# A change to a kernel

A Trainium2 kernel in raw Bass for eight cores. Each change is traced through the code before it is run; then its result is given, and at the end why.

## The inputs

From the reference program:

~~~python
D_MODEL = 1024
BATCH = 16
SEQ = 2048
DEPTH = 2
N_MIXERS = 2
GRID_W = 64
RMS_EPS = 1e-6
GN_EPS = 1e-6
ROPE_THETA = 10000.0
RET_HEADS = 4
RET_QK_DIM = D_MODEL // RET_HEADS
RET_V_DIM = 2 * RET_QK_DIM
RET_CHUNK = 128
RET_QK_W = RET_HEADS * RET_QK_DIM
RET_V_W = RET_HEADS * RET_V_DIM
RET_IN_W = 2 * RET_QK_W + 2 * RET_V_W
ATTN_HEAD_DIM = 128
ATTN_Q_HEADS = D_MODEL // ATTN_HEAD_DIM
ATTN_KV_HEADS = 2
ATTN_GROUP = ATTN_Q_HEADS // ATTN_KV_HEADS
ATTN_IN_W = (ATTN_Q_HEADS + 2 * ATTN_KV_HEADS) * ATTN_HEAD_DIM
Q_BLOCK = 128
D_FF = 4 * D_MODEL
N_RET_LAYERS = (DEPTH + 1) // 2
N_ATTN_LAYERS = DEPTH // 2
kernel_name = "hybrid_retention_gqa_axial_encoder"
def setup_inputs(seed: int = 0) -> dict:
    key = jax.random.key(seed)
    ks = jax.random.split(key, 16)
    f32 = jnp.float32
    def w(k, shape, fan_in):
        return jax.random.normal(k, shape, f32) * (fan_in ** -0.5)
    def gain(k, shape):
        return 1.0 + 0.05 * jax.random.normal(k, shape, f32)
    base = jnp.log(-jnp.log(1.0 - 2.0 ** (-5.0 - jnp.arange(RET_HEADS, dtype=f32))))
    return {
        "x": jax.random.normal(ks[0], (BATCH, SEQ, D_MODEL), f32),
        "norm_mix": gain(ks[1], (DEPTH, D_MODEL)),
        "norm_mlp": gain(ks[2], (DEPTH, D_MODEL)),
        "mlp_w1": w(ks[3], (DEPTH, D_MODEL, D_FF), D_MODEL),
        "mlp_w2": w(ks[4], (DEPTH, D_FF, D_MODEL), D_FF),
        "ret_w_in": w(ks[5], (N_RET_LAYERS, D_MODEL, RET_IN_W), D_MODEL),
        "ret_w_out": w(ks[6], (N_RET_LAYERS, RET_V_W, D_MODEL), RET_V_W),
        "ret_decay_fwd": base[None, :] + 0.05 * jax.random.normal(ks[7], (N_RET_LAYERS, RET_HEADS), f32),
        "ret_decay_bwd": base[None, :] + 0.05 * jax.random.normal(ks[8], (N_RET_LAYERS, RET_HEADS), f32),
        "attn_w_in": w(ks[9], (N_ATTN_LAYERS, D_MODEL, ATTN_IN_W), D_MODEL),
        "attn_w_out": w(ks[10], (N_ATTN_LAYERS, D_MODEL, D_MODEL), D_MODEL),
        "attn_q_norm": gain(ks[11], (N_ATTN_LAYERS, ATTN_HEAD_DIM)),
        "attn_k_norm": gain(ks[12], (N_ATTN_LAYERS, ATTN_HEAD_DIM)),
        "final_norm": gain(ks[13], (D_MODEL,)),
    }
~~~

## The kernel

This version passes the check below. Parts that the changes do not touch are left out, as marked.

~~~python
import contextlib
import numpy as np
import concourse.bass as bass
import concourse.mybir as mybir
from concourse.bass_utils import run_bass_kernel_spmd
F32 = mybir.dt.float32
BF16 = mybir.dt.bfloat16
AF = mybir.ActivationFunctionType
ALU = mybir.AluOpType
AX = mybir.AxisListType
NCORES = 8
D = 1024
SEQ = 2048
NSEQ = 2
KB = 1024
NCT = 2 * 256 + 256 + 256 + 4 + 128
NRING = 6
R0 = 64 * KB
# ... lines 19 to 25 stand in the diff
    return q + o
# ... lines 27 to 47 left out
def build():
    nc = bass.Bass("TRN2", target_bir_lowering=False)
    def din(name, shape):
        return nc.dram_tensor(name, list(shape), F32, kind="ExternalInput").ap()
# ... lines 52 to 67 left out
    yg_d = nc.dram_tensor("yg_scr", [SEQ, 2048], BF16, kind="Internal").ap()
    xn_d = nc.dram_tensor("xn_scr", [SEQ, D], BF16, kind="Internal").ap()
    at_d = nc.dram_tensor("at_scr", [SEQ, 512], F32, kind="Internal").ap()
    with contextlib.ExitStack() as es:
        def zone(name, nbytes):
            return es.enter_context(nc.sbuf_tensor("sb_" + name, [128, nbytes // 4], F32))
# ... lines 74 to 80 left out
        ps = es.enter_context(nc.psum_tensor("psall", [128, 8, 512], F32))
# ... lines 82 to 93 left out
        def M(off, dims, dt):
            return view(Mz, off, dims, dt)
        X = M(0, [16, D], F32)
        uT = view(uTz, 0, [8, SEQ], BF16)
        U = view(Uz, 0, [2, D], BF16)
# ... lines 99 to 101 left out
        ident = view(stz, 0, [128], BF16)
# ... lines 103 to 132 left out
        XIB = [M(55 * KB, [2, 256], F32), M(59 * KB, [2, 256], F32)]
        qT = M(R0, [2, SEQ], BF16)
        kT = M(R0 + 8 * KB, [2, SEQ], BF16)
        vR = M(R0 + 16 * KB, [16, 512], BF16)
        TF = [M(R0 + (32 + 2 * i) * KB, [512], F32) for i in range(7)]
# ... lines 138 to 143 stand in the diff
        CSA = M(R0 + 37 * KB, [2, 8, 64], F32)
        TQA = [M(R0 + 41 * KB, [2, 2, 2, 128], F32), view(Uz, 0, [2, 2, 2, 128], F32)]
        XS = M(R0 + 36 * KB, [2, D], F32)
        UX = M(R0 + 44 * KB, [D], BF16)
        kTa = M(R0, [2, SEQ], BF16)
# ... lines 149 to 152 left out
        ON = M(R0 + 30 * KB, [2, 4, 128], BF16)
# ... lines 154 to 156 left out
        KR = M(R0 + 45312, [2, 2, 2, 128], BF16)
# ... lines 158 to 164 left out
        def P(b):
            return ps[:, b, :]
        def P2(b):
            return ps[:, b:b + 2, :].rearrange("p a b -> p (a b)")
        def Pb(b):
            return ps[:, b, :].bitcast(BF16)
        def sem(name):
            return es.enter_context(nc.semaphore(name))
        p_tr, p_v, p_qk, p_kt, p_sb, p_sf, p_sc, p_y, p_g, p_o, p_h, p_w2, p_kv, p_q, p_s, p_av, p_op = [
            sem("p_" + n) for n in "tr v qk kt sb sf sc y g o h w2 kv q s av op".split()]
        a_rs, a_v, a_kz, a_yn, a_sg, a_gr, a_relu, a_exp, a_kv, a_qsq, a_krs, a_qrs, a_hc, a_lg, a_x, a_lo = [
# ... lines 176 to 179 left out
        g_rope, g_qx, g_yg, g_h, g_k, g_kr, g_q, g_qr, g_at = [
# ... lines 181 to 184 left out
        m_ring = [sem("m_ring%d" % i) for i in range(NRING)]
        m_ringb = [sem("m_ringb%d" % i) for i in range(NRING)]
        m_g = [sem("m_g%d" % i) for i in range(2)]
        m_xs = [sem("m_xs%d" % i) for i in range(8)]
        m_xl = [sem("m_xl%d" % i) for i in range(8)]
        m_out = [sem("m_out%d" % i) for i in range(8)]
        m_yg = [sem("m_yg%d" % i) for i in range(4)]
# ... lines 192 to 203 stand in the diff
        for i, ld in enumerate(loads):
# ... lines 205 to 218 left out
        def n_add(s, k, c):
            return 144 * s + 16 * k + c
        def n_u(s, k, c):
            return 48 * s + 16 * k + c
# ... lines 223 to 228 left out
        def u_ready(e, s, k, c):
            e.wait_ge(m_tu[c % 2], 16 * (n_u(s, k, c) // 2 + 1))
# ... lines 231 to 240 left out
        tile_step = {(u[0], u[1]): unit_step[i] for i, u in enumerate(units) if u[2] == 1}
        def rot_b(c):
            return Bq[c % 2 if c < Q_FIRST else 0]
# ... lines 244 to 250 stand in the diff
                    return e.matmul(out, w, x, start=start, stop=stop, skip_group_check=True)
                return e.matmul(out, w, x, start=start, stop=stop)
            def first_transposes(c):
                b = c % 4
                e.wait_ge(d_u, c + 1)
# ... lines 256 to 299 left out
            def k_transposes(hh, b):
                bk = 6 + b % 2
# ... lines 302 to 347 left out
            def gate(hh, b, i, w):
                c = 2 * b + i
                if c < 2:
                    e.wait_ge(d_rope, 2 * (8 * hh + 7))
                elif c == 2:
                    e.wait_ge(a_kz, 8 * hh + 7)
                else:
                    e.wait_ge(d_gt, 16 * hh + (1 if c == 4 else c - 1))
                for k in range(8):
                    ins = mm(P(bank_gate(c)), uT[:, k, c * 128:(c + 1) * 128], w[:, k, :], k == 0, k == 7)
                ins.then_inc(p_g, 1)
# ... lines 359 to 385 left out
            def retention_head(s, h):
# ... lines 387 to 415 left out
                for b in range(8):
                    if b != 1:
                        gate(hh, b, 0, w)
                    if b == 0:
# ... lines 420 to 426 stand in the diff
                        gate(hh, 1, 0, w)
# ... lines 428 to 440 stand in the diff
                    elif c == 1:
                        e.wait_ge(d_adt, 8 * (4 * s + 4))
# ... lines 443 to 454 stand in the diff
                if q == 0:
                    for c in range(4 * t, 4 * t + 4):
                        u_ready(e, s, 2 * l, c)
                for m in range(8):
                    n = base + 8 * order + m
                    if q == 0 and order == 0 and m < 4:
                        if l == 0:
                            e.wait_ge(d_gt, 16 * (4 * s + 4))
                            e.wait_ge(a_yn, 16 * (4 * s + 4))
                        else:
                            e.wait_ge(a_exp, STEPS * (s + 1))
                    else:
                        e.wait_ge(a_relu, n - 3)
# ... lines 468 to 471 left out
            def mlp_w2(s, l, q):
# ... lines 473 to 476 left out
                for c in range(16):
                    bk = 4 + 2 * (c % 2)
# ... lines 479 to 481 left out
                    if c < 2 and l == 1 and q == 0:
                        e.wait_ge(d_ev, 64 * (s + 1))
                        e.wait_ge(d_oadd, 32 * (s + 1))
                    else:
                        e.wait_ge(d_add, n_add(s, 1 + 4 * l + q, c) - 1)
                    for k in range(8):
                        for hf in range(2):
                            ins = mm(P(bk + hf), h1[:, k, c * 128:(c + 1) * 128], w[k // 4][:, k % 4, hf * 512:(hf + 1) * 512],
                                     k == 0, k == 7)
# ... lines 491 to 496 stand in the diff
                        has_weights(e, ("w1", s, 4 * l + q, i))
# ... lines 498 to 524 stand in the diff
                ins.then_inc(p_kv, 1)
            def q_half(s, c, hf, n):
                w = ring_cols(slot_of[("aq", s, 0, hf)])
                if c == 0 and hf == 0:
                    e.wait_ge(d_add, n_add(s, 4, 15))
# ... lines 530 to 537 left out
            def free_spare(s, n):
# ... lines 539 to 555 stand in the diff
                else:
                    e.wait_ge(d_oadd, 32 * s + 2 * c + hf + 1)
            def out_half(s, c, hf, n):
                if c % 4 == 0 and hf == 0:
                    qb = c // 4
                    e.wait_ge(m_on[0], 16 * (16 * s + 4 * qb + 4))
                    e.wait_ge(m_on[1], 16 * (16 * s + 4 * qb + 4))
                    if c == 0:
# ... lines 564 to 570 stand in the diff
                    w = ring_rows(slot_of[("ao", s, 0, h // 4)])
                    ins = mm(P(bank_of_unit(n)), uT[:, h, c * 128:(c + 1) * 128], w[:, h % 4, hf * 512:(hf + 1) * 512], h == 0, h == 7)
# ... lines 573 to 575 left out
            def spare_work(s):
                for i, (kind, c, hf) in enumerate(units):
# ... lines 578 to 589 stand in the diff
                    if h == 0 and i == 0:
# ... lines 591 to 608 stand in the diff
                    h, i = (n // 8) % 8, n % 8
                    hq = 32 * s + n // 8
                    if n + 2 < STEPS:
# ... lines 612 to 617 stand in the diff
                        e.wait_ge(d_va, 1 + s)
                    for a in range(4):
                        if i == 0 and a % 2 == 0 and n > 0:
                            e.wait_ge(d_ev, 2 * hq - 1 + a // 2)
                        bk, lo = 4 + a // 2, (a % 2) * 130
                        for j in range(2):
                            kt = 2 * i + j
# ... lines 625 to 630 stand in the diff
# ... lines 631 to 634 left out
        def scalar_program(e):
# ... lines 636 to 674 left out
            def retention_head(s, h):
# ... lines 676 to 722 left out
                def sg_second(n, m):
                    e.wait_ge(a_lo, m)
                    return mine(e.activation(SG[n % 4], SG[n % 4], AF.Ln, bias=onev))
                def sg_third(n, m):
                    e.wait_ge(a_lo, m)
                    e.activation(SG[n % 4], SG[n % 4], AF.Exp, scale=-1.0).then_inc(a_sg, 1)
# ... lines 729 to 734 left out
                def normalised(b, i):
# ... lines 736 to 742 left out
                    e.activation(TF[3 + n % 3], P(bank_y(n)), AF.Identity, scale=grs[:, b % 2, i:i + 1],
                                 bias=gnm[:, b % 2, i:i + 1]).then_inc(a_yn, 1)
                for b in range(9):
# ... lines 746 to 758 stand in the diff
# ... lines 759 to 775 left out
            def mlp(s, l):
                for q in range(4):
# ... lines 778 to 792 left out
                    for c in range(16):
# ... lines 794 to 800 left out
                        if q == 3 and l == 1:
# ... lines 802 to 816 stand in the diff
# ... lines 817 to 819 left out
                e.activation(KR[:, (c // 2) % 2, :, :, :], pk, AF.Square)
                e.copy(va[:, c:c + 2, :, 0:128], pv).then_inc(a_kv, 1)
# ... lines 822 to 872 left out
        def vector_program(e):
# ... lines 874 to 955 left out
            def gated(hh, b, i):
                n = 16 * hh + 2 * b + i
                e.wait_ge(a_sg, n + 1)
                e.tensor_tensor(SG[n % 4], P(bank_gate(n)), SG[n % 4], op=ALU.mult).then_inc(d_gt, 1)
            def retention_head(s, h):
# ... lines 961 to 990 left out
# ... lines 991 to 1020 stand in the diff
# ... lines 1021 to 1031 left out
            def out_square(s, c):
                k = n_u(s, 2, c)
                e.wait_ge(d_oadd, 32 * s + 2 * c + 2)
                e.wait_ge(m_tu[c % 2], 16 * (k // 2))
                e.scalar_tensor_tensor(U[:, c % 2, :], X[:, c, :], 1.0, X[:, c, :], op0=ALU.mult, op1=ALU.mult,
                                       accum_out=ssn[:, c:c + 1]).then_inc(d_osq, 1)
            def mlp(s, l):
                for q in range(4):
# ... lines 1040 to 1051 stand in the diff
                            scale_u(s, 2, 15, G[:, GS[s][3], :])
# ... lines 1053 to 1055 left out
                    if q == 3 and l == 0:
                        e.wait_ge(d_h, 64 * (2 * s + 1))
                        e.wait_ge(g_h, 64 * (2 * s + 1))
                        if s == 0:
# ... lines 1060 to 1065 stand in the diff
                            kv_sums(s, c - 5)
                        add_tile(s, 1 + 4 * l + q, c, p_w2, 16 * (8 * s + 4 * l + q) + c + 1)
                        if s == 0 and l == 0 and q in (1, 2) and c % 4 == 3:
                            next_x_scale(8 * (q - 1) + 3 + c // 4)
# ... lines 1070 to 1075 stand in the diff
                    e.wait_ge(m_tu[c % 2], 16 * (n_u(s, 1, c) // 2))
                    scale_u(s, 1, c, G[:, GS[s][2], :])
                else:
                    e.wait_ge(a_rs, n_rs(s, 3, c))
# ... lines 1080 to 1086 stand in the diff
                if c > 0:
                    e.wait_ge(g_kr, n)
# ... lines 1089 to 1091 left out
                ins.then_inc(d_kab, 1)
# ... lines 1093 to 1126 left out
            def head_out(s, hq):
# ... lines 1128 to 1133 left out
                if hq >= 2:
                    e.wait_ge(m_on[hq % 2], 16 * (16 * s + hq // 2))
                e.wait_ge(d_lo, m)
                for a in range(2):
                    e.tensor_tensor(on[:, 2 * a:2 * a + 2, :], pv[a][:, :, 0:128],
# ... lines 1139 to 1150 stand in the diff
                        head_out(s, n // 8 - 1)
                    for i in units_at.get(n - 1, ()):
# ... lines 1153 to 1155 left out
                        else:
                            out_add(s, c, hf, 2 * Q_FIRST + i)
                            if hf == 1:
                                out_square(s, c)
# ... lines 1160 to 1168 stand in the diff
            e.tensor_copy(ident, tid).then_inc(d_c, 1)
# ... lines 1170 to 1181 left out
        def gpsimd_program(e):
            issued = [0]
            def load_weights(n=1):
                for _ in range(n):
# ... lines 1186 to 1191 left out
                    if i >= NRING:
                        done, of = last_use(loads[i - NRING])
# ... lines 1194 to 1368 left out
        def sync_program(e):
            def gain(s, i):
                e.dma_start(out=G[:, GS[s][i], :], in_=gains_d[i]).then_inc(m_g[GS[s][i]], 16)
# ... lines 1372 to 1381 left out
            def store_y(hh, h, c):
                n = 16 * hh + c
                e.wait_ge(g_yg, n + 1)
                e.dma_start(out=yg_d[c * 128:(c + 1) * 128, h * 512:(h + 1) * 512], in_=YGN[:, n % 4, :]).then_inc(m_yg[n % 4], 16)
            def load_y(s, c):
                yl = c if c < 4 else 4 + c % 4
# ... lines 1388 to 1390 left out
                    e.wait_ge(p_y, 64 * s + 56)
# ... lines 1392 to 1400 stand in the diff
                if c == 6:
# ... lines 1402 to 1404 left out
                        e.wait_ge(m_yg[i], 16 * (16 * s + 16))
# ... lines 1406 to 1415 stand in the diff
                    for c in range(16):
# ... lines 1417 to 1425 left out
                    if h == 0 and s == 0:
                        gain(s, 1)
            def retention_out(s):
                load_y(s, 4)
# ... lines 1430 to 1444 stand in the diff
                    e.dma_start(out=QKG.rearrange("p a b -> p (a b)"), in_=qkg_d).then_inc(m_qkg, 16)
# ... lines 1446 to 1453 left out
            def next_x(c):
# ... lines 1455 to 1460 left out
                e.dma_start(out=XS[:, c % 2, :], in_=x_d[1, c * 128:(c + 1) * 128, :]).then_inc(m_xs[c % 2], 16)
            def next_x_out(c):
                e.wait_ge(d_x, c + 1)
                e.dma_start(out=xn_d[c * 128:(c + 1) * 128, :], in_=UX).then_inc(m_ux, 16)
            def next_u(c):
                if c == 0:
# ... lines 1467 to 1475 stand in the diff
                    tables_in(0)
# ... lines 1477 to 1485 left out
                            next_x(c + 2)
# ... lines 1487 to 1500 stand in the diff
                    table_k(s, 2)
                    table_q(s, 0)
# ... lines 1503 to 1515 stand in the diff
                        e.dma_start(out=y_d[s, c * 128:(c + 1) * 128, :], in_=X[:, c, :]).then_inc(m_out[c % 8], 16)
            def table_k(s, c):
                n = 8 * s + c // 2
                if c >= 4:
                    e.wait_ge(d_kab, n - 1)
                elif c == 2:
                    e.wait_ge(d_u, 16 + n_u(s, 0, 15) + 1)
# ... lines 1523 to 1532 left out
            def table_q(s, c):
                if c >= 2:
# ... lines 1535 to 1581 stand in the diff
                if c == 1:
                    gain(0, 0)
                if c == 4:
                    e.wait_ge(m_ring[0], 16)
                if c >= 8:
                    e.wait_ge(d_u, c - 7)
                e.dma_start(out=XS0[:, c % 8, :], in_=x_d[0, c * 128:(c + 1) * 128, :]).then_inc(m_xs[c % 8], 16)
# ... lines 1589 to 1670 left out
~~~

## The check

Each version is built for the chip and then run in the instruction-level simulator with its race detector on. The run must end, and the outputs must be finite and agree with the reference within bounds. A version can fail by a data race, a semaphore race, a deadlock, NaN or inf, wrong values, a read of memory that it has not written, or a refusal by the build. The simulator fills memory that was never written with NaN and refuses most reads of bytes that still belong to an earlier tile.

## Change 1, to the kernel above

~~~diff
--- before.py
+++ after.py
@@ -19,7 +19,7 @@
 STEPS = 256
 Q_FIRST = 4
 def spare(n):
-    return 5 if n % 8 == 0 else 1
+    return (3, 3, 2, 0, 0, 3, 3, 2, 0, 0, 0, 3, 3, 2, 0, 0)[n % 16]
 def spare_units():
     q = [("q", c, hf) for c in range(Q_FIRST, 16) for hf in range(2)]
     o = [("o", c, hf) for c in range(12) for hf in range(2)]
@@ -138,6 +138,8 @@
         SG = [TF[0], TF[1], TF[2], TF[6]]
         YL = [M(i * 4 * KB, [16, 128], BF16) for i in (2, 3, 4, 5)] + [
             M(R0 + i * 4 * KB, [16, 128], BF16) for i in range(4)]
+        YT = [M(R0 + (16 + 4 * i) * KB, [16, 128], BF16) for i in range(2)]
+        XB = [M(R0 + (36 + 2 * i) * KB, [D], BF16) for i in range(4)]
         h1 = M(R0, [8, SEQ], BF16)
         RL = [M(R0 + 32 * KB, [512], F32), M(R0 + 34 * KB, [512], F32)]
         QKG = M(R0 + 36 * KB, [4, 64], F32)
@@ -192,12 +194,13 @@
         m_yl = [sem("m_yl%d" % i) for i in range(8)]
         m_tk = [sem("m_tk%d" % i) for i in range(2)]
         m_atw = [sem("m_atw%d" % i) for i in range(2)]
-        m_tu = [sem("m_tu%d" % i) for i in range(2)]
-        m_xt = [sem("m_xt%d" % i) for i in range(4)]
-        m_kr = [sem("m_kr%d" % i) for i in range(4)]
-        m_qr = [sem("m_qr%d" % i) for i in range(2)]
+        m_tu = [sem("d_tu%d" % i) for i in range(2)]
+        m_xt = [sem("a_xt%d" % i) for i in range(4)]
+        d_kt = [sem("d_kt%d" % i) for i in range(2)]
+        p_tu, p_ty, p_tk, p_tq, p_to, p_tx, d_ty = [sem(n) for n in "p_tu p_ty p_tk p_tq p_to p_tx d_ty".split()]
+        m_qr = [sem("d_tq%d" % i) for i in range(2)]
         m_tq = [sem("m_tq%d" % i) for i in range(2)]
-        m_on = [sem("m_on%d" % i) for i in range(2)]
+        m_on = [sem("d_to%d" % i) for i in range(2)]
         loads = weight_loads()
         slot_of, full_a, full_b = {}, {}, {}
         na, nb = [0] * NRING, [0] * NRING
@@ -244,7 +247,13 @@
         def rot_q(c):
             return QR[c if c < Q_FIRST else c % 2]
         def bank_of_unit(n):
-            return (4, 5, 2, 3)[n % 4] if n < 2 * Q_FIRST else 6 + n % 2
+            return 4 + n % 4 if n < 2 * Q_FIRST else 6
+        def bank_u(k, c):
+            return (2 + c % 2, 2, 7)[k]
+        def bank_k(c):
+            return 3 if c < 12 else 7
+        def bank_q(c):
+            return 6 if c < Q_FIRST else 7
         def tensor_program(e):
             def mm(out, w, x, start, stop, shared=False):
                 if shared:
@@ -420,7 +429,8 @@
                         k_transposes(hh, 1)
                         k_transposes(hh, 0)
                         state_back(hh, 2)
-                    gate(hh, b, 1, w)
+                    if b != 1:
+                        gate(hh, b, 1, w)
                     if b == 0:
                         state_back(hh, 1)
                         scores(hh, 0)
@@ -428,13 +438,89 @@
                     if b < 7:
                         state_forward(hh, b)
                         scores(hh, b + 1)
+                    if b == 1:
+                        gate(hh, 1, 1, w)
                     y_tile(hh, b, 0)
                     y_tile(hh, b, 1)
+            used7 = [None]
+            def take7(done, of):
+                if used7[0]:
+                    e.wait_ge(*used7[0])
+                used7[0] = (done, of)
+            def transpose_u(s, k, c):
+                n = n_u(s, k, c)
+                e.wait_ge(d_u, 16 + n + 1)
+                if k == 2:
+                    take7(m_tu[c % 2], 16 * (n // 2 + 1))
+                elif k == 1 and c > 0:
+                    e.wait_ge(m_tu[(c - 1) % 2], 16 * ((n - 1) // 2 + 1))
+                elif k == 1:
+                    e.wait_ge(a_relu, 128 * (2 * s + 1))
+                elif c >= 2:
+                    e.wait_ge(m_tu[c % 2], 16 * (n // 2))
+                else:
+                    e.wait_ge(a_yn, 16 * (4 * s + 4))
+                for j in range(8):
+                    ins = e.transpose(Pb(bank_u(k, c))[:, j * 128:(j + 1) * 128], U[:, c % 2, j * 128:(j + 1) * 128], ident)
+                ins.then_inc(p_tu, 1)
+            def transpose_y(s, c):
+                yl = c if c < 4 else 4 + c % 4
+                e.wait_ge(m_yl[yl], 16 * (s + 1) if c < 4 else 16 * (3 * s + c // 4))
+                if c > 0:
+                    e.wait_ge(d_ty, 16 * s + c)
+                else:
+                    e.wait_ge(d_gt, 16 * (4 * s + 4))
+                for j in range(16):
+                    ins = e.transpose(Pb(j // 8)[:, (j % 8) * 128:(j % 8 + 1) * 128], YL[yl][:, j, :], ident)
+                ins.then_inc(p_ty, 1)
+            def transpose_k(s, c):
+                n = 8 * s + c // 2
+                e.wait_ge(g_kr, n + 1)
+                if c >= 12:
+                    take7(d_kt[(c // 2) % 2], 16 * (4 * s + c // 4 + 1))
+                    e.wait_ge(d_qab, 32 * s + 2 * Q_FIRST)
+                elif c == 0:
+                    e.wait_ge(a_relu, 128 * (2 * s + 1))
+                else:
+                    e.wait_ge(d_kt[(c // 2 - 1) % 2], 16 * (4 * s + (c - 2) // 4 + 1))
+                for h in range(2):
+                    for j in range(2):
+                        ins = e.transpose(Pb(bank_k(c))[:, (2 * h + j) * 128:(2 * h + j + 1) * 128], KR[:, (c // 2) % 2, j, h, :], ident)
+                ins.then_inc(p_tk, 1)
+            def transpose_q(s, c):
+                e.wait_ge(g_qr, 16 * s + c + 1)
+                if c >= Q_FIRST:
+                    take7(m_qr[c % 2], 16 * (8 * s + c // 2 + 1))
+                elif c == 0:
+                    e.wait_ge(d_qab, 32 * s + 2 * Q_FIRST)
+                else:
+                    e.wait_ge(m_qr[(c - 1) % 2], 16 * (8 * s + (c - 1) // 2 + 1))
+                for h in range(8):
+                    ins = e.transpose(Pb(bank_q(c))[:, h * 128:(h + 1) * 128], rot_q(c)[:, h, :], ident)
+                ins.then_inc(p_tq, 1)
+            def transpose_o(s, hq):
+                e.wait_ge(d_ev, 2 * (32 * s + hq) + 2)
+                take7(m_on[hq % 2], 16 * (16 * s + hq // 2 + 1))
+                for a in range(4):
+                    ins = e.transpose(Pb(7)[:, a * 128:(a + 1) * 128], ON[:, hq % 2, a, :], ident)
+                ins.then_inc(p_to, 1)
+            def transpose_x(c):
+                e.wait_ge(m_xs[4 + c % 4], 16 * (c // 4 + 3))
+                if c >= 2:
+                    e.wait_ge(m_xt[(c - 2) % 4], 16 * ((c - 2) // 4 + 1))
+                else:
+                    e.wait_ge(a_relu, 256)
+                for j in range(8):
+                    ins = e.transpose(Pb(c % 2)[:, j * 128:(j + 1) * 128], XB[c % 4][:, j * 128:(j + 1) * 128], ident)
+                ins.then_inc(p_tx, 1)
             def retention_out(s):
                 for i in range(4):
                     has_weights(e, ("ro", s, 0, i))
                 w = [ring_rows(slot_of[("ro", s, 0, i)]) for i in range(4)]
+                transpose_y(s, 0)
                 for c in range(16):
+                    if c < 15:
+                        transpose_y(s, c + 1)
                     bk = 4 + 2 * (c % 2)
                     if c == 0:
                         e.wait_ge(d_sf, 14 * (4 * s + 4))
@@ -443,12 +529,14 @@
                         e.wait_ge(a_yn, 16 * (4 * s + 4))
                     else:
                         e.wait_ge(d_add, n_add(s, 0, c) - 1)
-                    yl = c if c < 4 else 4 + c % 4
-                    e.wait_ge(m_yl[yl], 16 * (s + 1) if c < 4 else 16 * (3 * s + c // 4))
+                    e.wait_ge(d_ty, 16 * s + c + 1)
                     for k in range(16):
                         for hf in range(2):
-                            ins = mm(P(bk + hf), YL[yl][:, k, :], w[k // 4][:, k % 4, hf * 512:(hf + 1) * 512], k == 0, k == 15)
+                            ins = mm(P(bk + hf), YT[c % 2][:, k, :], w[k // 4][:, k % 4, hf * 512:(hf + 1) * 512], k == 0, k == 15)
                     ins.then_inc(p_o, 1)
+                    if c > 1:
+                        transpose_u(s, 0, c - 2)
+                transpose_u(s, 0, 14)
             def mlp_w1(s, l, q, t, w):
                 base = 32 * (8 * s + 4 * l + q)
                 order = t
@@ -491,6 +579,12 @@
                     ins.then_inc(p_w2, 1)
                     if l == 0 and q == 3 and c >= 4 and c % 2 == 0:
                         kv_pair(s, c - 4)
+                    if l == 0 and q == 3 and c >= 2:
+                        transpose_u(s, 1, c - 2)
+                    if l == 0 and q == 3 and c >= 6 and c % 2 == 0:
+                        transpose_k(s, c - 6)
+                    if l == 1 and q == 3 and s == 0:
+                        transpose_x(c)
             def mlp(s, l):
                 for q in range(4):
                     for i in range(2):
@@ -498,27 +592,32 @@
                     w = [ring_cols(slot_of[("w1", s, 4 * l + q, i)]) for i in range(2)]
                     for t in range(4):
                         mlp_w1(s, l, q, t, w)
+                        if l == 0 and q == 0 and t == 0:
+                            transpose_u(s, 0, 15)
+                        if l == 1 and q == 0 and t == 1:
+                            for c in (14, 15):
+                                transpose_u(s, 2, c)
                         if l == 1 and q == 0 and t == 0:
                             for c in range(12, 16):
                                 for hf in range(2):
                                     for _ in out_half(s, c, hf, 2 * Q_FIRST + 2 * c + hf):
                                         pass
+                                if c >= 14:
+                                    transpose_u(s, 2, c - 2)
                     mlp_w2(s, l, q)
             def kv_pair(s, c):
                 n = 8 * s + c // 2
                 w = ring_cols(slot_of[("kv", s, 0, 0)])
                 if c == 0:
                     has_weights(e, ("kv", s, 0, 0))
-                b = 2 * ((c // 2) % 2)
+                b = 0
                 u_ready(e, s, 1, c)
                 u_ready(e, s, 1, c + 1)
-                if c < 4:
+                if c < 2:
                     e.wait_ge(a_relu, 128 * (2 * s + 1))
                 else:
-                    e.wait_ge(a_kv, n - 1)
-                    e.wait_ge(d_kab, n - 1)
-                if c == 14:
-                    e.wait_ge(d_qab, 32 * s + 2 * Q_FIRST)
+                    e.wait_ge(a_kv, n)
+                    e.wait_ge(d_kab, n)
                 for j in range(2):
                     for k in range(8):
                         ins = mm(P(b + j), uT[:, k, (c + j) * 128:(c + j + 1) * 128], w[:, k, :], k == 0, k == 7)
@@ -539,17 +638,16 @@
                 if n < 2:
                     return
                 if n < 4:
-                    e.wait_ge(a_kv, 8 * s + 6)
-                    e.wait_ge(d_kab, 8 * s + 6)
+                    e.wait_ge(d_add, n_add(s, 5, 0))
                     return
                 if n < 2 * Q_FIRST:
                     e.wait_ge(a_qsq, 2 * Q_FIRST * s + n - 3)
                     e.wait_ge(d_qab, 32 * s + n - 3)
                     return
-                if n < 2 * Q_FIRST + 2 and n >= 2 * Q_FIRST:
-                    e.wait_ge(d_add, n_add(s, 5, 0))
+                if n == 2 * Q_FIRST:
+                    e.wait_ge(m_qr[1], 16 * (8 * s + 2))
                     return
-                before = n - 2
+                before = n - 1
                 kind, c, hf = units[before - 2 * Q_FIRST]
                 if kind == "q":
                     e.wait_ge(d_qab, 32 * s + 2 * c + hf + 1)
@@ -564,7 +662,7 @@
                         has_weights(e, ("ao", s, 0, 0))
                         has_weights(e, ("ao", s, 0, 1))
                 if c >= 12:
-                    e.wait_ge(d_oadd, 32 * s + 2 * c + hf - 1)
+                    e.wait_ge(d_oadd, 32 * s + 2 * c + hf)
                 else:
                     free_spare(s, n)
                 for h in range(8):
@@ -578,12 +676,21 @@
                     n = 2 * Q_FIRST + i
                     yield from (q_half if kind == "q" else out_half)(s, c, hf, n)
             def attention(s):
+                transpose_u(s, 1, 14)
                 for c in range(Q_FIRST):
                     for hf in range(2):
                         for _ in q_half(s, c, hf, 2 * c + hf):
                             pass
+                    if c == 0:
+                        transpose_u(s, 1, 15)
+                    if c == 1:
+                        transpose_k(s, 10)
                 kv_pair(s, 12)
                 kv_pair(s, 14)
+                for c in range(Q_FIRST):
+                    transpose_q(s, c)
+                transpose_k(s, 12)
+                transpose_k(s, 14)
                 work = spare_work(s)
                 def step_scores(n):
                     qb, h, i = n // 64, (n // 8) % 8, n % 8
@@ -591,18 +698,27 @@
                         e.wait_ge(m_qr[0], 16 * (8 * s + 2 * qb + 2))
                         e.wait_ge(m_qr[1], 16 * (8 * s + 2 * qb + 2))
                     if n < 8:
-                        e.wait_ge(m_kr[2 * (i % 2)], 16 * (4 * s + i // 2 + 1))
-                        e.wait_ge(m_kr[2 * (i % 2) + 1], 16 * (4 * s + i // 2 + 1))
+                        e.wait_ge(d_kt[i % 2], 16 * (4 * s + i // 2 + 1))
                     if n >= 2:
                         e.wait_ge(a_exp, STEPS * s + n - 1)
                     else:
-                        e.wait_ge(a_kv, 8 * s + 7 + n)
-                        e.wait_ge(d_kab, 8 * s + 7 + n)
+                        e.wait_ge(a_kv, 8 * s + 8)
+                        e.wait_ge(d_kab, 8 * s + 8)
+                        e.wait_ge(d_kt[1], 16 * (4 * s + 3))
                     for j in range(2):
                         kt = 2 * i + j
                         ins = mm(P(2 * (n % 2) + j), kTa[:, h // 4, kt * 128:(kt + 1) * 128],
                                  uT[:, h, qb * 512:(qb + 1) * 512], True, True)
                     ins.then_inc(p_s, 1)
+                def transposes_at(n):
+                    if n % 8 == 3 and n > 8:
+                        transpose_o(s, n // 8 - 1)
+                    for c in range(Q_FIRST, 16):
+                        if tile_step["q", c] + 12 == n:
+                            transpose_q(s, c)
+                    for c in range(12):
+                        if tile_step["o", c] + 12 == n or n == STEPS and tile_step["o", c] + 12 > n:
+                            transpose_u(s, 2, c)
                 step_scores(0)
                 step_scores(1)
                 for n in range(STEPS):
@@ -612,6 +728,7 @@
                         step_scores(n + 2)
                     for _ in range(spare(n)):
                         next(work, None)
+                    transposes_at(n)
                     e.wait_ge(a_exp, STEPS * s + n + 1)
                     if n == 0:
                         e.wait_ge(d_qab, 32 * s + 2 * Q_FIRST)
@@ -625,6 +742,8 @@
                             ins = mm(P(bk)[:, lo:lo + 129], PT[:, n % 3, j * 512 + a * 128:j * 512 + (a + 1) * 128],
                                      va[:, kt, h // 4, 0:129], kt == 0 and a % 2 == 0, kt == 15, True)
                     ins.then_inc(p_av, 1)
+                transposes_at(STEPS)
+                transpose_o(s, 31)
             for s in range(NSEQ):
                 for h in range(4):
                     retention_head(s, h)
@@ -746,13 +865,16 @@
                     n = 16 * hh + 2 * b
                     if b < 8:
                         m0 = sg_first(n, b, 0)
+                    if b == 1:
+                        m0 = sg_second(n, m0)
+                        sg_third(n, m0)
                     if b > 0:
                         ms = stat_first(b - 1)
-                    if b < 8:
+                    if b < 8 and b != 1:
                         m0 = sg_second(n, m0)
                     if b > 0:
                         stat_second(b - 1, ms)
-                    if b < 8:
+                    if b < 8 and b != 1:
                         sg_third(n, m0)
                     if b > 0:
                         normalised(b - 1, 0)
@@ -802,15 +924,18 @@
                             if c < 2:
                                 u_free(s, 3, c)
                             norm_sums(c, U[:, c % 2, :], s, 8)
+                            if s == 0:
+                                e.wait_ge(p_tx, c + 1)
+                                e.copy(uT[:, :, c * 128:(c + 1) * 128],
+                                       Pb(c % 2).rearrange("p (a b) -> p a b", a=8)).then_inc(m_xt[c % 4], 16)
             def kv_pair(s, c):
                 n = 8 * s + c // 2
-                b = 2 * ((c // 2) % 2)
+                b = 0
                 pk = ps[:, b:b + 2, 0:256].rearrange("p a (h d) -> p a h d", d=128)
                 pv = ps[:, b:b + 2, 256:512].rearrange("p a (h d) -> p a h d", d=128)
                 e.wait_ge(p_kv, n + 1)
                 if c >= 4:
-                    e.wait_ge(m_kr[2 * ((c // 2) % 2)], 16 * (4 * s + c // 4))
-                    e.wait_ge(m_kr[2 * ((c // 2) % 2) + 1], 16 * (4 * s + c // 4))
+                    e.wait_ge(d_kt[(c // 2) % 2], 16 * (4 * s + c // 4))
                 if c == 0:
                     e.wait_ge(d_va, 1 + s)
                     e.wait_ge(g_h, 64 * (2 * s + 1))
@@ -991,30 +1116,62 @@
                 for b in range(8):
                     if b > 0:
                         y_shift(hh, b - 1)
-                    gated(hh, b, 0)
+                    if b != 1:
+                        gated(hh, b, 0)
                     if b < 7:
                         state_forward(h, hh, b)
                         decayed(h, hh, b + 1)
                     y_stats(hh, b, 0)
                     gated(hh, b, 1)
+                    if b == 0:
+                        gated(hh, 1, 0)
                     y_stats(hh, b, 1)
                 y_shift(hh, 7)
             def first_evict(c):
                 e.wait_ge(p_tr, c + 1)
                 e.tensor_copy(uT[:, :, c * 128:(c + 1) * 128],
                               Pb(c % 4).rearrange("p (a b) -> p a b", a=8)).then_inc(d_ut, 1)
+            def put_u(s, k, c):
+                n = n_u(s, k, c)
+                e.wait_ge(p_tu, n + 1)
+                e.tensor_copy(uT[:, :, c * 128:(c + 1) * 128],
+                              Pb(bank_u(k, c)).rearrange("p (a b) -> p a b", a=8)).then_inc(m_tu[c % 2], 16)
+            def put_y(s, c):
+                e.wait_ge(p_ty, 16 * s + c + 1)
+                if c >= 2:
+                    e.wait_ge(p_o, 16 * s + c - 1)
+                e.tensor_copy(YT[c % 2].rearrange("p (a b) d -> p a (b d)", a=2),
+                              ps[:, 0:2, :].bitcast(BF16)).then_inc(d_ty, 1)
+            def put_k(s, c):
+                e.wait_ge(p_tk, 8 * s + c // 2 + 1)
+                e.tensor_copy(kTa[:, :, c * 128:(c + 2) * 128],
+                              Pb(bank_k(c))[:, 0:512].rearrange("p (a b) -> p a b", a=2)).then_inc(d_kt[(c // 2) % 2], 16)
+            def put_q(s, c):
+                e.wait_ge(p_tq, 16 * s + c + 1)
+                e.tensor_copy(uT[:, :, c * 128:(c + 1) * 128],
+                              Pb(bank_q(c)).rearrange("p (a b) -> p a b", a=8)).then_inc(m_qr[c % 2], 16)
+            def put_o(s, hq):
+                qb, h = hq // 8, hq % 8
+                e.wait_ge(p_to, 32 * s + hq + 1)
+                e.tensor_copy(uT[:, h, qb * 512:(qb + 1) * 512], Pb(7)[:, 0:512]).then_inc(m_on[hq % 2], 16)
             def add_tile(s, k, c, done, of):
                 e.wait_ge(done, of)
                 e.tensor_tensor(X[:, c, :], X[:, c, :], P2(4 + 2 * (c % 2)), op=ALU.add).then_inc(d_add, 1)
             def retention_out(s):
                 g = G[:, 1 - s, :]
                 e.wait_ge(m_g[1 - s], 16 * (1 if s == 0 else 3))
+                put_y(s, 0)
+                put_y(s, 1)
                 for c in range(17):
                     if c < 16:
                         e.wait_ge(m_xl[c % 8], 16 * (2 * s + c // 8 + 1))
                         add_tile(s, 0, c, p_o, 16 * s + c + 1)
                     if c > 0:
                         scale_u(s, 0, c - 1, g)
+                    if c > 1:
+                        put_u(s, 0, c - 2)
+                    if c + 2 < 16:
+                        put_y(s, c + 2)
             def relu_square(s, l, q, t, m):
                 n = 32 * (8 * s + 4 * l + q) + 8 * t + m
                 e.wait_ge(a_relu, n + 1)
@@ -1040,12 +1197,19 @@
                     for t in range(4):
                         for m in range(0, 8, 2):
                             relu_square(s, l, q, t, m)
+                        if l == 0 and q == 0 and t == 0:
+                            put_u(s, 0, 15)
+                        if l == 1 and q == 0 and t == 1:
+                            put_u(s, 2, 14)
+                            put_u(s, 2, 15)
                         if s == 0 and l == 0 and 0 <= 8 * (q - 1) + t - 1 < 16:
                             next_x_scale(8 * (q - 1) + t - 1)
                         if l == 1 and q == 0 and t == 0:
                             for c in range(12, 16):
                                 for hf in range(2):
                                     out_add(s, c, hf, 2 * Q_FIRST + 2 * c + hf)
+                                if c >= 14:
+                                    put_u(s, 2, c - 2)
                                 out_square(s, c)
                                 if c > 12:
                                     scale_u(s, 2, c - 1, G[:, GS[s][3], :])
@@ -1060,6 +1224,10 @@
                             e.wait_ge(a_x, 16)
                         e.memset(va[:, :, :, 128:130], 1.0).then_inc(d_va, 1)
                     for c in range(16):
+                        if q == 3 and l == 0 and c >= 3:
+                            put_u(s, 1, c - 3)
+                        if q == 3 and l == 0 and c >= 7 and c % 2 == 1:
+                            put_k(s, c - 7)
                         if q == 3 and l == 0 and c >= 5 and c % 2 == 1:
                             norm_after(s, l, c - 1)
                             kv_products(s, c - 5)
@@ -1070,6 +1238,8 @@
                         if q == 3 and c > 0 and not (l == 0 and c >= 5 and c % 2 == 1):
                             norm_after(s, l, c - 1)
                     if q == 3:
+                        if l == 0:
+                            put_u(s, 1, 13)
                         norm_after(s, l, 15)
             def norm_after(s, l, c):
                 if l == 0:
@@ -1080,7 +1250,7 @@
                     scale(X[:, c, :], X[:, c, :], c, G[:, GS[s][4], :]).then_inc(d_fin, 1)
             def kv_products(s, c):
                 n = 8 * s + c // 2
-                b = 2 * ((c // 2) % 2)
+                b = 0
                 pk = ps[:, b:b + 2, 0:256].rearrange("p a (h d) -> p a h d", d=128)
                 e.wait_ge(a_kv, n + 1)
                 e.wait_ge(m_tk[(c // 2) % 2], 16 * (n // 2 + 1))
@@ -1139,12 +1309,20 @@
                                     rden[:, hq % 2, a, :].unsqueeze(2).to_broadcast([128, 2, 128]),
                                     op=ALU.mult).then_inc(d_ev, 1)
             def attention(s):
+                put_u(s, 1, 14)
+                put_u(s, 1, 15)
                 for c in range(Q_FIRST):
                     for hf in range(2):
                         q_products(s, c, hf, 2 * c + hf)
+                    if c == 1:
+                        put_k(s, 10)
                 for c in (12, 14):
                     kv_products(s, c)
                     kv_sums(s, c)
+                for c in range(Q_FIRST):
+                    put_q(s, c)
+                put_k(s, 12)
+                put_k(s, 14)
                 e.wait_ge(m_g[GS[s][3]], GN[s][3])
                 for n in range(STEPS + 1):
                     if n % 8 == 0 and n > 0:
@@ -1160,9 +1338,22 @@
                     for c in range(12):
                         if tile_step["o", c] + 8 == n:
                             scale_u(s, 2, c, G[:, GS[s][3], :])
+                    if n < STEPS:
+                        if n % 8 == 3 and n > 8:
+                            put_o(s, n // 8 - 1)
+                        for c in range(Q_FIRST, 16):
+                            if tile_step["q", c] + 12 == n:
+                                put_q(s, c)
+                        for c in range(12):
+                            if tile_step["o", c] + 12 == n:
+                                put_u(s, 2, c)
                 for c in range(12):
                     if tile_step["o", c] + 8 > STEPS:
                         scale_u(s, 2, c, G[:, GS[s][3], :])
+                for c in range(12):
+                    if tile_step["o", c] + 12 >= STEPS:
+                        put_u(s, 2, c)
+                put_o(s, 31)
             e.wait_ge(m_id, 16)
             e.memset(epsv, 1e-6)
             e.memset(onev, 1.0)
@@ -1392,9 +1583,9 @@
                 if c == 4:
                     e.wait_ge(p_y, 64 * (s + 1))
                 if c >= 8:
-                    e.wait_ge(p_o, 16 * s + c - 3)
+                    e.wait_ge(p_ty, 16 * s + c - 3)
                 e.wait_ge(m_yg[c % 4], 16 * (4 * (4 * s + 3) + c // 4 + 1))
-                e.dma_start_transpose(out=YL[yl], in_=yg_d[c * 128:(c + 1) * 128, :]).then_inc(m_yl[yl], 16)
+                e.dma_start(out=YL[yl].rearrange("p a b -> p (a b)"), in_=yg_d[c * 128:(c + 1) * 128, :]).then_inc(m_yl[yl], 16)
             def load_x(s, c):
                 if 2 <= c < 6:
                     e.wait_ge(p_o, 16 * s + c - 1)
@@ -1406,10 +1597,6 @@
                 if c >= 8:
                     e.wait_ge(m_xl[c % 8], 16 * (2 * s + 1))
                 e.dma_start(out=X[:, c, :], in_=x_d[s, c * 128:(c + 1) * 128, :]).then_inc(m_xl[c % 8], 16)
-            def transpose_u(s, k, c):
-                n = n_u(s, k, c)
-                e.wait_ge(d_u, 16 + n + 1)
-                e.dma_start_transpose(out=uT[:, :, c * 128:(c + 1) * 128], in_=U[:, c % 2, :]).then_inc(m_tu[c % 2], 16)
             def retention(s):
                 for h in range(4):
                     hh = 4 * s + h
@@ -1430,15 +1617,15 @@
                 for c in range(17):
                     if c < 4:
                         load_x(s, c + 2)
-                    if c > 0:
-                        transpose_u(s, 0, c - 1)
                     if c < 3:
                         load_y(s, c + 5)
                     if 2 <= c < 12:
                         load_x(s, c + 4)
                     if 4 <= c < 12:
                         load_y(s, c + 4)
-                gain(s, 2) if s == 0 else None
+                if s == 0:
+                    e.wait_ge(d_u, 16 + n_u(0, 0, 15) + 1)
+                    gain(0, 2)
             def tables_in(half):
                 rows = slice(half * 1024, (half + 1) * 1024)
                 if half == 0:
@@ -1467,9 +1654,8 @@
                     e.wait_ge(p_h, 256)
                     e.wait_ge(m_ux, 16 * 16)
                 if c >= 4:
-                    e.wait_ge(m_xt[c % 4], 16 * (c // 4))
-                e.dma_start_transpose(out=uT[:, :, c * 128:(c + 1) * 128], in_=xn_d[c * 128:(c + 1) * 128, :]
-                                      ).then_inc(m_xt[c % 4], 16)
+                    e.wait_ge(p_tx, c - 3)
+                e.dma_start(out=XB[c % 4], in_=xn_d[c * 128:(c + 1) * 128, :]).then_inc(m_xs[4 + c % 4], 16)
             def mlp(s, l):
                 if s == 0 and l == 0:
                     e.wait_ge(g_yg, 64)
@@ -1487,14 +1673,13 @@
                 elif l == 0:
                     gain(s, 2)
                 else:
-                    for c in range(12, 16):
-                        transpose_u(s, 2, c)
+                    e.wait_ge(d_u, 16 + n_u(s, 2, 15) + 1)
                     gain(s, 4)
                     if s == 0:
                         constants()
                         gain(1, 1)
                 if l == 1 and s == 0:
-                    for c in range(8):
+                    for c in range(4):
                         next_u(c)
                 if l == 0:
                     table_k(s, 0)
@@ -1503,13 +1688,11 @@
                     table_q(s, 1)
                 for c in range(16):
                     if l == 0:
-                        transpose_u(s, 1, c)
                         if c >= 4 and c % 2 == 0:
                             table_k(s, c)
-                            transpose_k(s, c - 4)
                     else:
-                        if s == 0 and c < 8:
-                            next_u(c + 8)
+                        if s == 0 and c < 12:
+                            next_u(c + 4)
                         e.wait_ge(d_fin, 16 * s + c + 1)
                         if c >= 8:
                             out_done(e, s, c - 8)
@@ -1535,47 +1718,13 @@
                     e.wait_ge(d_qab, 32 * s + 2 * c - 2)
                 e.dma_start(out=TQ[:, c % 2, :, :], in_=at_d[c * 128:(c + 1) * 128, 0:256].rearrange("p (a f) -> p a f", a=2)
                             ).then_inc(m_tq[c % 2], 16)
-            def transpose_k(s, c):
-                n = 8 * s + c // 2
-                e.wait_ge(g_kr, n + 1)
-                for j in range(2):
-                    e.dma_start_transpose(out=kTa[:, :, (c + j) * 128:(c + j + 1) * 128],
-                                          in_=KR[:, (c // 2) % 2, j, :, :].rearrange("p h d -> p (h d)")
-                                          ).then_inc(m_kr[2 * ((c // 2) % 2) + j], 16)
-            def transpose_q(s, c):
-                e.wait_ge(g_qr, 16 * s + c + 1)
-                e.wait_ge(p_kv, 8 * s + c // 2 + 1)
-                e.dma_start_transpose(out=uT[:, :, c * 128:(c + 1) * 128],
-                                      in_=rot_q(c).rearrange("p h d -> p (h d)")).then_inc(m_qr[c % 2], 16)
-            def transpose_o(s, hq):
-                qb, h = hq // 8, hq % 8
-                e.wait_ge(d_ev, 2 * (32 * s + hq) + 2)
-                e.dma_start_transpose(out=uT[:, h, qb * 512:(qb + 1) * 512].rearrange("p (a q) -> p a q", a=4),
-                                      in_=ON[:, hq % 2, :, :].rearrange("p a d -> p (a d)")).then_inc(m_on[hq % 2], 16)
             def attention(s):
-                table_q(s, 2)
-                table_q(s, 3)
-                for c in range(Q_FIRST):
-                    transpose_q(s, c)
-                    if c < 2:
-                        table_q(s, c + 4)
-                for c in (12, 14):
-                    transpose_k(s, c)
+                for c in range(2, 6):
+                    table_q(s, c)
+                e.wait_ge(d_kab, 8 * s + 8)
                 gain(s, 3)
-                for n in range(STEPS + 1):
-                    if n % 8 == 0 and n > 0:
-                        transpose_o(s, n // 8 - 1)
-                    for c in range(Q_FIRST, 16):
-                        if tile_step["q", c] + 10 == n:
-                            transpose_q(s, c)
-                            if c + 2 < 16:
-                                table_q(s, c + 2)
-                    for c in range(12):
-                        if tile_step["o", c] + 10 == n:
-                            transpose_u(s, 2, c)
-                for c in range(12):
-                    if tile_step["o", c] + 10 > STEPS:
-                        transpose_u(s, 2, c)
+                for c in range(6, 16):
+                    table_q(s, c)
             e.dma_start(out=tid, in_=ctab_d[:, NCT - 128:NCT]).then_inc(m_id, 16)
             e.dma_start(out=lg, in_=dec_d).then_inc(m_dec, 16)
             for c in range(16):
~~~

### Trace

1. The hunks, in order.
   - `spare` changes its pattern.
   - New views: `YT` (R0+16..24 KB) and `XB` (R0+36..44 KB).
   - Semaphores: `m_tu`, `m_xt`, `m_qr`, `m_on` are renamed; `d_kt`, `p_tu`, `p_ty`, `p_tk`, `p_tq`, `p_to`, `p_tx`, `d_ty` are added.
   - `bank_of_unit` becomes 4..7, then 6; `bank_u` is 2+c%2, 2 or 7; `bank_k` is 3 or 7; `bank_q` is 6 or 7.
   - TensorE: gate (1,1) moves, transposes replace DMA transposes, and the kv, spare and score waits change.
   - ScalarE: sigmoid order at b=1, copies for `transpose_x`, kv bank 0.
   - VectorE: `gated(hh,1,0)` moves, `put_*` evictions are added.
   - SP: transposing DMAs become plain loads or go.

2. Gates: can the new order block? TensorE now issues c=0, 1, 2 in b=0 and c=3 after `scores(hh, 2)`. c=3 needs `d_gt` at 16hh+2. VectorE order is tile 0, 1, 2, then 3, so the count comes from tiles 0 and 1. `gated(hh,1,0)` precedes `y_stats(hh,0,1)`, and ScalarE now finishes `sg_third` for tile 2 ahead of `stat_first(0)`. No cycle appears there.

3. `spare`: 16 entries sum to 24, so 256 steps give 384 calls, which is 48 units of 8. The old pattern gave 12 per 8 steps, the same. Units are `q + o`. Unit 24, the first `o`, starts at n=128 and needs head 7, transposed at n=67. Unit 32 (c=4) starts at 171 and needs head 15, at 131. Unit 40 starts at 213 and needs head 23, at 195. None blocks TensorE ahead of its own transpose.

4. Attention order: `transposes_at(n)` runs o, q, u; the vector loop runs `put_o`, `put_q`, `put_u` in the same order. For c=11 the unit ends at 253, so both sides do it after the loop: `tile_step["o", c] + 12 > n` at n=STEPS against `>= STEPS`. Bank 7 is handed on by `take7`, each user waiting for the preceding eviction. `out_square(c)` needs `put_u(c-2)`: tiles two apart end at least 21 steps apart, against the delay of 12. That place holds.

5. `retention_out`: banks 0 and 1 hold y transposes. `transpose_y(c+1)` waits `d_ty` ≥ 16s+c+1, met by `put_y(c)`. `put_y(2)` sits at the end of vector trip 0 and needs `p_o` ≥ 16s+1, from tile 0. `transpose_u(s,0,0)` is issued after tile 2 and needs `d_u` from vector trip 1. The queues advance. `YT` overlays `vR`, but `put_y` follows `p_ty`, and the Trainium skill's TensorE page says matmuls complete in program order, so earlier reads of `vR` are past.

6. Which banks does `mlp_w1` use? Its matmul lines are left out, but the waits identify them. The rotation is four deep (`e.wait_ge(a_relu, n - 3)`). The first four tiles wait `d_gt` and `a_yn`, the signals that `transpose_y(0)` uses for banks 0 and 1 and `transpose_u(s,0,0)` and `transpose_u(s,0,1)` for banks 2 and 3. For l=1 they wait `a_exp` at STEPS(s+1), which frees score banks `P(2 * (n % 2) + j)`, 0..3. `mlp_w2` takes 4..7. The new `transpose_u` for k=1 and `transpose_x`, in banks 2 and 0..1, also wait for `a_relu`. So w1 occupies banks 0..3.

7. Is the handover from bank 2/3 transposes to w1 closed? At s=0, the end of `retention_out` issues `transpose_u(0,0,13)` into bank 3 at c=15, then `transpose_u(0,0,14)` into bank 2. The latter waits `d_u` ≥ 31 and `m_tu[0]` ≥ 112, so `put_u(12)` is done, but nothing covers `put_u(13)` or `put_u(14)`. On VectorE, `put_u(14)` comes in trip 16, after `scale_u(15)`. TensorE enters `mlp_w1(0,0,0,0)`: `u_ready` covers only c=0..3, and m=0..3 wait `d_gt` ≥ 64 and `a_yn` ≥ 64, both long met. Weight waits concern loads, not these evictions. Four tiles over four banks therefore write banks 2 and 3 with no order against VectorE's reads of `Pb(2)` and `Pb(3)`.

8. Does a later signal close it transitively? `a_relu` is first waited at m=4; by then all four banks have been written once. So the pair is unordered whichever rotation is used.

9. `transpose_u(s, 0, 15)` after t=0. `n_u`=15 at s=0, and `bank_u(0,15)` = 3. Its waits are `d_u` ≥ 32 and, by the branch `c >= 2`, `m_tu[1]` ≥ 16·7 = 112, which is `put_u(13)`. The w1 tiles m=4..7 have just been issued. The last of them waited `a_relu` ≥ 4, so only m=0..3 are known read. One of m=4..7 sits in bank 3, still to be read by ScalarE's relu. The transpose has no `a_relu` wait and follows directly in TensorE's queue, so it can overwrite that tile. A question is whether `d_u` or `m_tu` implies the relu: both come from VectorE operations in `retention_out` (`scale_u(15)`, `put_u(13)`), ahead of any `relu_square`. They do not.

10. The exit is open too: at t=1 the bank 3 tile waits only `a_relu` of four tiles earlier, while VectorE runs `put_u(0,0,15)` after the t=0 `relu_square` calls. Nothing ties that eviction to TensorE's next write of bank 3. The skill's PSUM page says two engines on one bank and quadrant at once raise an error and that the hardware does not arbitrate.

11. Remaining places, briefly. In the l=0, q=3 loop, k=1 transposes use bank 2 and wait for the last relu and the preceding `put_u`; kv pairs in banks 0..1 wait `a_kv` and `d_kab`. At l=1, `transpose_u(2,14)` and `(2,15)` go to bank 7 through `take7`, outside w1's banks. `XB` refills wait `p_tx` ≥ c−3, and `m_xs[4..7]` start at 32, so 16·(c//4+3) is right. Increments of 16 on compute instructions: the skill's overview says compute semaphores increment by 1, so a build refusal is a small residual chance, although the waits themselves are consistent in 16s.

12. Weighing: steps 7 and 9 are unordered accesses to PSUM banks 2 and 3 on every schedule, met at the first MLP of sequence 0. No printed wait closes them, and wrong values would only be a consequence. The forecast is a data race on a PSUM bank between TensorE and VectorE or ScalarE. The residual doubt is the unprinted w1 bank choice, which the waits strongly indicate.

Verdict before the run: it fails with a data race (chance of passing: 9 in 100).

### Result

The version failed with a data race.

~~~text
PsumBankConflict: PSUM bank conflict (core 0): DVE READ(psall) and the earlier PE WRITE(psall) both use PSUM bank 2, partitions 0-31, and nothing orders them: the earlier instruction is PE instruction #3406 and engine DVE is only synchronized with PE instructions through #3384.
Prior Instruction I-4167 :  PE Matmult out=[dt.float32@psall_set+1024:[[4096, 128], [1, 512]]] in=[dt.bfloat16@sb_uT_set+10240:[[16384, 128], [1, 512]], dt.bfloat16@sb_ring_set+19200:[[24576, 128], [1, 128]]] start_tensor_calc=False stop_tensor_calc=False tile_size=(128, 128) tile_position=(0, 0) 
Current Instruction I-34559 : DVE TensorCopy out=[dt.bfloat16@sb_uT_set+1792:[[16384, 128], [2048, 8], [1, 128]]] in=[dt.bfloat16@psall_set+2048:[[8192, 128], [1, 1024]]]  update:S[d_tu0]+=16
~~~

## Trying a fix

Steps 7, 9 and 10 found it: the DVE copy to `sb_uT_set+1792` (14*128) is `put_u(0,0,14)`, reading bank 2; the earlier PE matmul there is a `mlp_w1` tile. The entry, the tile 15 transpose and its exit need waits, as does `transpose_x`'s exit.

~~~diff
--- before.py
+++ after.py
@@ -548,4 +548,6 @@
                     if q == 0 and order == 0 and m < 4:
                         if l == 0:
+                            u_ready(e, s, 0, 13)
+                            u_ready(e, s, 0, 14)
                             e.wait_ge(d_gt, 16 * (4 * s + 4))
                             e.wait_ge(a_yn, 16 * (4 * s + 4))
@@ -586,4 +588,7 @@
                     if l == 1 and q == 3 and s == 0:
                         transpose_x(c)
+                        if c == 15:
+                            e.wait_ge(m_xt[2], 64)
+                            e.wait_ge(m_xt[3], 64)
             def mlp(s, l):
                 for q in range(4):
@@ -594,5 +599,7 @@
                         mlp_w1(s, l, q, t, w)
                         if l == 0 and q == 0 and t == 0:
+                            e.wait_ge(a_relu, 256 * s + 8)
                             transpose_u(s, 0, 15)
+                            u_ready(e, s, 0, 15)
                         if l == 1 and q == 0 and t == 1:
                             for c in (14, 15):
~~~

The waits put both last evictions before the first MLP tiles, relu tile 7 before transpose 15, and its eviction before t=1. No cycle appears: those VectorE and ScalarE operations need only work TensorE has already issued. The 64 counts four copies of 16 per `m_xt` semaphore. Later phases, above all the handovers around attention and the reuse of left-out buffers by `XB`, have not yet run, so a hidden second fault is the main risk. Chance of passing: 62 in 100.

The patched version passed the check.

The pass confirms the patch as a whole; it was not run on a chip, and no hunk was run alone. It cures the fault and gives up the overlap of the first w1 tiles with the last evictions. "as does `transpose_x`'s exit" was a guess at left-out lines of sequence 1, so that need is unproven. `u_ready(e, s, 0, 15)` stands before all of t=1, though likely only m=3 and m=7 there use bank 3.

## Why change 1 failed

The rule is that TensorE may write the same quadrant of a PSUM bank again only after a wait or a draining barrier that covers the other engine's last read of it; signals older than that read do not order it. It comes from the message's "nothing orders them" and the PSUM page. Before the change U was transposed by DMA and held no bank here, so the same w1 waits were enough. A chip would likely be harmed (not run): the page says such collisions are not arbitrated and return wrong data.

The trace in hindsight. The forecast of a data race was right, and step 7 decided it, with tile 14 in bank 2 as the printed pair. Step 6 inferred w1's banks from waits because the matmul lines are left out; the message confirms bank 2. Steps 3 and 4 rest on eight yields per unit, also left out.

The result settles step 11's doubt: the build took a VectorE increment of 16, printed as `update:S[d_tu0]+=16`. The second fault, steps 9 and 10 (tile 15 in bank 3 amid w1 tiles), stays likely, since no run showed it by itself; the patched version orders both its entry and its exit.

To carry over. When a DMA transpose is replaced by a TensorE transpose through PSUM, check that the next phase's first writes to that bank wait for the last evictions, including tiles evicted after the producing loop has ended.
